# A change to a kernel

A Trainium2 kernel in Tile. Each change is traced through the code before it is run; then its result is given, and at the end why.

## The inputs

From the reference program:

~~~python
D_MODEL = 1024
BATCH = 1
SEQ = 512
DEPTH = 2
N_MIXERS = 2
RMS_EPS = 1e-6
ROPE_THETA = 10000.0
Q_BLOCK = 128
MAX_POS_OFFSET = 4096
DA_HEADS = 8
DA_QK_DIM = 64
DA_V_DIM = 2 * DA_QK_DIM
DA_WIDTH = DA_HEADS * DA_V_DIM
MLA_HEADS = 8
MLA_Q_LORA = 384
MLA_KV_LORA = 256
MLA_NOPE = 128
MLA_ROPE = 64
MLA_V = 128
MLA_WIDTH = MLA_HEADS * MLA_V
MLA_IN = MLA_Q_LORA + MLA_KV_LORA + MLA_ROPE + MLA_WIDTH
DEPTH_2 = 1
D_MIX = D_MODEL
HEAD_DIM = 64
D_ATTN = D_MIX // 2
N_HEADS = D_ATTN // HEAD_DIM
D_CONV = D_MIX - D_ATTN
D_IN = 3 * D_ATTN + 2 * D_CONV
CONV_WIDTH = 31
DILATED_BRANCHES = ((128, 1), (512, 4), (2048, 16))
ATTN_BLOCK = 128
N_GROUPS = 4
EXPERTS_PER_GROUP = 8
N_EXPERTS = N_GROUPS * EXPERTS_PER_GROUP
TOP_K_INNER = 2
D_EXPERT = D_MODEL // 2
MOE_BLOCK = 256
NORM_EPS = 1e-6
N_MOD = 6
_drawn_inputs = setup_inputs
def setup_inputs(seed=0):
    out = dict(first_inputs(seed))
    for name, value in second_inputs(seed + 1).items():
        if name != "x":
            out[name + "_2"] = value
    return out
def setup_inputs(seed=0):
    import zlib
    import numpy as np
    out = dict(_drawn_inputs(seed))
    spreads = {}
    factors = {'norm_g0': 4.371,
     'lam_q1': 4.156,
     'lam_k1': 5.876,
     'lam_q2': 8.0,
     'lam_k2': 8.0,
     'subln_g': 5.071,
     'ada_b1': 3.972,
     'norm_g1': 7.307,
     'q_a_norm_g': 8.0,
     'kv_a_norm_g': 6.588,
     'b_mod_2': 4.143,
     'g_norm1_2': 8.0,
     'conv_b_2': 8.0,
     'conv_ln_g_2': 8.0,
     'conv_ln_b_2': 8.0,
     'g_norm2_2': 4.768,
     'b_router_group_2': 5.712,
     'b_router_expert_2': 8.0}
    for name, (base, spread) in spreads.items():
        noise = np.random.default_rng([zlib.crc32(name.encode()), seed]).standard_normal(out[name].shape)
        drawn = base * np.exp(spread * noise) if base else spread * noise
        out[name] = __import__('jax').numpy.asarray(drawn.astype(out[name].dtype))
    for name, factor in factors.items():
        out[name] = (out[name] * factor).astype(out[name].dtype)
    return out
~~~

## The kernel

This version passes the check below. Parts that the changes do not touch are left out, as marked.

~~~python
import math
from contextlib import ExitStack
import numpy as np
import concourse.bass as bass
import concourse.tile as tile
from concourse import mybir
from concourse._compat import with_exitstack
from concourse.masks import make_identity
F32 = mybir.dt.float32
F32R = mybir.dt.float32r
I32 = mybir.dt.int32
AF = mybir.ActivationFunctionType
# ... lines 13 to 15 left out
P = 128
D = 1024
S = 512
KT = D // P
TT = S // P
# ... lines 21 to 33 left out
def packed_constants():
# ... lines 35 to 46 left out
    for j in range(2):
        for i in range(TT):
            k[:, K_AID + 4 * j + i] = j * S + i * P + np.arange(P) + 1
    half = 32
    inv = np.power(10000.0, -np.arange(half) / half).astype(np.float32)
    k[:, K_INV] = np.tile(inv, 4)
    for i in range(8):
        k[np.arange(P), K_DIAG + i * P + np.arange(P)] = -8.0 * 2.0 ** -(i + 1)
    return k
class Block:
    def __init__(self, ctx, tc, I, out):
        self.tc, self.nc, self.I, self.out = tc, tc.nc, I, out
        self.const = ctx.enter_context(tc.tile_pool(name="const", bufs=1))
        self.ps = ctx.enter_context(tc.tile_pool(name="ps", bufs=1, space=PSUM))
        self.dram = ctx.enter_context(tc.tile_pool(name="dram", bufs=1, space=bass.MemoryType.DRAM))
        self.later = []
# ... lines 63 to 69 stand in the diff
        self.win = [mybir.EngineType.Activation, mybir.EngineType.DVE]
    def bank(self, tag, bufs):
        return self.ps.tile([P, 512], F32, tag=tag, bufs=bufs, name="ps_" + tag)
    def mm(self):
        return self.bank("mm", 4)
    def sc(self):
        return self.bank("sc", 2)
    def tp(self):
        return self.bank("tp", 1)
    def pv(self):
        return self.bank("pv", 1)
    def ring(self):
        self.nring += 1
        more = self.wr2 is not None and self.nring % (self.nraw + 4) >= self.nraw
        pool, bufs = (self.wr2, 4) if more else (self.wr, self.nraw)
        return pool.tile([P, 1024], F32, tag="raw", name="raw", bufs=bufs)
    def load_raw(self, src):
        dims = list(src.shape[1:])
        raw = self.ring()
# ... lines 89 to 98 left out
    def split_w(self, raw, perm=None):
        nc = self.nc
        kt, n = raw.shape[1:]
        hi = self.wr.tile([P, 512], F32R, tag="hi", name="hi")[:, :kt * n].rearrange("p (k n) -> p k n", k=kt)
        lo = self.wr.tile([P, 512], F32R, tag="lo", name="lo")[:, :kt * n].rearrange("p (k n) -> p k n", k=kt)
        if perm is None:
            nc.scalar.copy(hi, raw)
            nc.gpsimd.tensor_tensor(lo, raw, hi, op=ALU.subtract)
        else:
            m, t, i = perm
            r = raw.rearrange("p k (m t i) -> p k m t i", m=m, t=t)
            for j in range(t):
                f = lambda x: x[:, :, j * m * i:(j + 1) * m * i].rearrange("p k (m i) -> p k m i", m=m)
                nc.scalar.copy(f(hi), r[:, :, :, j])
                nc.gpsimd.tensor_tensor(f(lo), r[:, :, :, j], f(hi), op=ALU.subtract)
        return hi, lo
    def weights(self, src, perm=None, seen=None):
        kt = src.shape[1]
        n = int(np.prod(src.shape[2:]))
        big, small = max(1, 1024 // n), max(1, 512 // n)
        for k0 in range(0, kt, big):
            kb = min(big, kt - k0)
            raw = self.load_raw(src[:, k0:k0 + kb])
            for k1 in range(0, kb, small):
# ... lines 123 to 125 left out
                hi, lo = self.split_w(raw[:, k1:k1 + kn, :], perm)
                yield k0 + k1, kn, hi, lo
    def proj_f(self, tiles, src, rhs, perm=None, seen=None):
        nc = self.nc
        kt = src.shape[1]
        w = int(np.prod(src.shape[2:])) // len(tiles)
        for k0, kn, hi, lo in self.weights(src, perm, seen):
            for i, t in enumerate(tiles):
                for k in range(kn):
                    rh, rl = rhs(k0 + k)
                    wh, wl = hi[:, k, i * w:(i + 1) * w], lo[:, k, i * w:(i + 1) * w]
                    first, last = k0 + k == 0, k0 + k == kt - 1
# ... lines 138 to 141 left out
    def scaled(self, pool, A):
        nc = self.nc
        hh = pool.tile([P, KT, S], F32R, tag="hh", name="xh")
        hl = pool.tile([P, KT, S], F32R, tag="hl", name="xl")
# ... lines 146 to 150 left out
    def proj_x(self, src, rhs, B):
# ... lines 152 to 160 left out
        self.drain(self.proj_f(t, src, rhs, seen=seen))
# ... lines 162 to 164 left out
    def proj_t(self, tiles, src, lhs):
        nc = self.nc
        kt = src.shape[1]
        for t in tiles:
            nc.tensor.matmul(t, self.zrow[:, 0:P], self.zrow, start=True, stop=True)
        for k0, kn, hi, lo in self.weights(src):
            for tt in range(TT):
                o = tiles[tt // 2][:, (tt % 2) * 256:(tt % 2) * 256 + 256]
                for k in range(kn):
                    xh, xl = lhs(k0 + k)
                    xh, xl = xh[:, tt * P:(tt + 1) * P], xl[:, tt * P:(tt + 1) * P]
                    wh, wl = hi[:, k, :], lo[:, k, :]
# ... lines 177 to 180 left out
    def acc_t(self, tiles, wts, kt, lhs):
        nc = self.nc
        for tt in range(TT):
            o = tiles[tt // 2][:, (tt % 2) * 256:(tt % 2) * 256 + 256]
            for k in range(kt):
                xh, xl = lhs(k)
                xh, xl = xh[:, tt * P:(tt + 1) * P], xl[:, tt * P:(tt + 1) * P]
                wh, wl = wts(k)
# ... lines 189 to 192 left out
    def split_x(self, hi, lo, src, lo_eng=None):
        nc = self.nc
        nc.scalar.copy(hi, src)
        (lo_eng or nc.vector).tensor_tensor(lo, src, hi, op=ALU.subtract)
    def split_p(self, hi, lo, src, parts=None):
# ... lines 198 to 202 left out
    def setup(self):
        nc, I, const = self.nc, self.I, self.const
        self.ident = const.tile([P, P], F32, name="ident")
# ... lines 206 to 214 left out
        self.silu = [const.tile([P, KT], F32, name=f"silu{i}") for i in range(2)]
        def columns(pool, names, dma, name):
            rows = []
            prow = pool.tile([P, P], F32, name=name)
            at = 0
# ... lines 220 to 321 left out
    def square(self, acc, t, scale=1.0, tag="acc0", bufs=1, add=None, sq=None):
# ... lines 323 to 330 left out
        (add or nc.vector).tensor_tensor(acc, acc, sq, op=ALU.add)
# ... lines 332 to 334 left out
        for i, acc in enumerate(accs):
# ... lines 336 to 341 left out
    def rstd(self, acc, n, eps=EPS, sums=None):
        V = self.nc.vector
# ... lines 344 to 354 left out
        for tt in range(TT):
# ... lines 356 to 359 left out
        V = self.nc.vector
# ... lines 361 to 366 left out
        for _ in range(3):
# ... lines 368 to 371 left out
    def make_h(self, pool, src, rstd, A, B):
        h, steps = self.h_steps(pool, src, rstd, A, B)
        self.drain(steps)
        return h
    def h_steps(self, pool, src, rstd, A, B):
        nc = self.nc
        hh = pool.tile([P, KT, S], F32R, tag="hh", name="hh")
        hl = pool.tile([P, KT, S], F32R, tag="hl", name="hl")
        def steps():
# ... lines 381 to 388 left out
    def rope(self, a, b, rows, pool, twice=False):
# ... lines 390 to 400 left out
        hl = pool.tile([P, 3, 1024], F32R, tag="rhl", name="rhl", bufs=1)
# ... lines 402 to 417 left out
        for kt in range(nk):
# ... lines 419 to 421 left out
    def residual(self, parts, src, gate, x, done=None, early=False, last=None):
        nc = self.nc
        def product(t, w, rhs, ks, start, stop):
            for f2 in range(2):
                for k in ks:
                    rh, rl = rhs(k)
                    wh, wl = (a[:, k, f2 * P:(f2 + 1) * P] for a in w)
                    nc.tensor.matmul(t[f2], wh, rh, start=start and k == ks[0], stop=False)
                    nc.tensor.matmul(t[f2], wh, rl, start=False, stop=False)
                    nc.tensor.matmul(t[f2], wl, rh, start=False, stop=stop and k == ks[-1])
# ... lines 432 to 445 left out
        for half in range(2):
# ... lines 447 to 471 left out
        I = self.I
# ... lines 473 to 480 left out
    def drain(*gens):
        for g in gens:
            for _ in g:
                pass
# ... lines 485 to 498 left out
        while name not in self.mods:
# ... lines 500 to 502 left out
        for _ in range(n):
# ... lines 504 to 512 left out
        for _ in steps:
# ... lines 514 to 527 left out
    def layer0(self):
        nc, tc, I = self.nc, self.tc, self.I
        w = I["w_in0"].rearrange("(k p) f -> p k f", p=P)
        with tc.tile_pool(name="da", bufs=1) as pl, tc.tile_pool(name="dar", bufs=2) as pr:
            units = [{} for _ in range(4)]
            h = self.first_unit(units[0], w, pl, pr)
            with tc.tile_pool(name="sp", bufs=1, side="right") as self.sp:
                self.drain(self.more)
# ... lines 536 to 545 left out
            A = self.affine(self.col["norm_g1"], self.mod("ada1")[:, 8:16], "A1")
# ... lines 547 to 552 left out
        self.acc = [None] if scale is None else [None, None]
# ... lines 554 to 567 left out
    def x_norm(self, out):
        self.drain(out)
# ... lines 570 to 574 left out
        self.rx = self.tmp.tile([P, 512], F32, tag="on", name="rx", bufs=1)
# ... lines 576 to 589 left out
    def da_rope(self, U, part, t, pr):
        hl = self.rope(t[0], t[1], P, pr, twice=(part == 1))
# ... lines 592 to 601 left out
    def first_unit(self, U, w, pl, pr):
        nc, I = self.nc, self.I
        V = nc.vector
        ada = self.const.tile([P, 16], F32, name="ada0")
        A = self.const.tile([P, KT], F32, name="A0")
# ... lines 607 to 609 left out
        h, steps = self.h_steps(pl, self.xT, self.rstd0, A, ada)
# ... lines 611 to 615 left out
        rows = {}
# ... lines 617 to 650 left out
        for j in range(4):
# ... lines 652 to 657 left out
            for part in range(2):
                hi, lo = self.split_w(rqk[:, :, 256 * part:256 * part + 256], (4, 2, 32))
                for i in range(2):
                    for k in range(2):
                        rh, rl = h(2 * j + k)
                        wh, wl = hi[:, k, i * P:(i + 1) * P], lo[:, k, i * P:(i + 1) * P]
                        t, first, last = qk[part][i], j + k == 0, 2 * j + k == KT - 1
# ... lines 665 to 667 left out
            hi, lo = self.split_w(rv[:, j % 2 * 2:j % 2 * 2 + 2, :])
            for tt in range(TT):
                o = vt[tt // 2][:, (tt % 2) * 256:(tt % 2) * 256 + 256]
                for k in range(2):
                    xh, xl = (x[:, tt * P:(tt + 1) * P] for x in h(2 * j + k))
                    wh, wl = hi[:, k, :], lo[:, k, :]
# ... lines 674 to 693 left out
        for kt in range(4):
# ... lines 695 to 698 left out
    def da_att(self, U, u, pl, pr):
# ... lines 700 to 732 left out
        def finish(i):
# ... lines 734 to 743 left out
            if qt == 3:
                o = out["o"]
                on = self.tmp.tile([P, 512], F32, tag="on", name="on", bufs=1)
                acc = self.square(None, o, tag="acc1")
                y = []
                def norm():
                    y.append(self.rstd(acc, 128, sums=sums[hd]))
                    self.drain(U["z"])
                    nc.vector.scalar_tensor_tensor(on, o, self.subg, U["zs"][:, hd, :], op0=ALU.mult, op1=ALU.mult)
                def gated():
                    nc.vector.tensor_tensor(on, on, self.rspread(y[0]), op=ALU.mult)
                    self.split_x(oh[:, hd, :], ol[:, hd, :], on)
# ... lines 756 to 764 left out
    def layer1(self):
        nc, tc, I = self.nc, self.tc, self.I
        w = I["w_in1"].rearrange("(k p) f -> p k f", p=P)
        self.phase = 1
        with tc.tile_pool(name="la", bufs=1) as pl:
# ... lines 770 to 775 left out
            rr = rope.enter_context(tc.tile_pool(name="lrope", bufs=2, side="right"))
            with tc.tile_pool(name="lraw", bufs=1) as pr:
                for name, c0, n, g in (("c", 384, 2, "kv_a_norm_g"), ("q", 0, 3, "q_a_norm_g")):
# ... lines 779 to 786 left out
                    for i in range(0, n if name == "q" else 0, 2):
                        m = min(2, n - i)
                        t = [self.mm() for _ in range(m)]
                        self.drain(self.proj_f(t, w[:, :, c0 + i * P:c0 + (i + m) * P], h))
# ... lines 791 to 794 left out
                    if name == "q":
                        t = self.mm()
                        self.drain(self.proj_f([t], w[:, :, 640:704], h))
# ... lines 798 to 809 left out
                    if name == "q":
# ... lines 811 to 813 left out
                        self.drain(units[0]["z"])
                    lat[name] = lambda k, lh=lh, ll=ll: (lh[:, k, :], ll[:, k, :])
            with ExitStack() as st:
                prs = [st.enter_context(tc.tile_pool(name="lar0", bufs=1))]
                for g in range(2):
                    a, b = self.mm(), self.mm()
                    self.drain(self.proj_f([a, b], wq[:, :, 4 * g:4 * g + 4, 128:192], lat["q"], perm=(4, 2, 32)))
                    hl = self.rope(a, b, P, rr)
                    for m in range(4):
                        self.move_q(qps[:, 4 * g + m, :], hl[32 * m:32 * m + 32])
                self.drain(self.la_proj(units[0], 0, lat, pl, prs[0]))
                self.pull_mods(2)
                rope.close()
                prs.append(st.enter_context(tc.tile_pool(name="lar1", bufs=1)))
# ... lines 828 to 838 left out
                self.drain(self.la_out(units[3], 3, self.x_done(None, self.col["final_norm_g"], prs[0])))
    def la_proj(self, U, hp, lat, pl, pr):
        nc, I = self.nc, self.I
# ... lines 842 to 870 left out
    def la_att(self, U, hp, kps, pl, pr):
# ... lines 872 to 898 left out
        def finish(i):
# ... lines 900 to 909 left out
            if qt == 3:
                self.drain(U["z"])
                on = self.tmp.tile([P, 512], F32, tag="on", name="on", bufs=1)
# ... lines 913 to 917 left out
    def block2(self):
        nc, tc, I = self.nc, self.tc, self.I
        w = I["w_in_2"][0].rearrange("(k p) f -> p k f", p=P)
        wo = I["w_out_2"][0]
        V = nc.vector
# ... lines 923 to 930 left out
        rx = self.tmp.tile([P, 512], F32, tag="on", name="rx", bufs=1)
        nc.scalar.copy(rx, self.rspread(y12))
        A = self.affine(self.col["g_norm1_2"], self.mod("mod0")[:, 8:16], "A2")
        V.tensor_tensor(A, A, g, op=ALU.mult)
        hp = self.hp
        with tc.tile_pool(name="dl", bufs=1) as pl, tc.tile_pool(name="dlr", bufs=2) as pr:
# ... lines 937 to 957 left out
            self.drain(self.conv_in(0, y, w, h, pl, pr))
            for c in (1, 2, 3):
                self.mix(self.conv_in(c, y, w, h, pl, pr), 2.6)
                self.drain(conv[c - 1])
# ... lines 962 to 975 left out
            self.drain(conv)
# ... lines 977 to 980 left out
            parts = [(0, lambda k: (oh[:, k, :], ol[:, k, :]))]
# ... lines 982 to 1003 left out
        for _ in att:
# ... lines 1005 to 1034 left out
        acc = self.mm()
# ... lines 1036 to 1044 left out
        acc = self.mm()
# ... lines 1046 to 1058 left out
        yh = pl.tile([P, 8, 512], F32R, tag="hh", name="yh")
        yl = pl.tile([P, 8, 512], F32R, tag="hl", name="yl")
# ... lines 1061 to 1065 left out
            th = self.tmp.tile([P, 512], F32, tag="on", name="th", bufs=1)
# ... lines 1067 to 1080 left out
    def dl_qk(self, U, j, w, h, pl, pr):
# ... lines 1082 to 1084 left out
        for part in range(2):
            t = self.mm()
            yield from self.proj_f([t], w[:, :, part * 512 + j * P:part * 512 + j * P + P], h)
            hl = pr.tile([P, 3, 512], F32R, tag="dhl", name="dhl")
# ... lines 1089 to 1098 left out
    def dl_att(self, U, j, o_parts, pr, dist, cnt, diag):
# ... lines 1100 to 1125 left out
        def finish(i):
# ... lines 1127 to 1135 left out
            self.transpose_p(pp.pop(i), nk, ph[:, :nk, qc], pq[:, :nk, qc])
            if qt % 2:
                for kt in range(nk):
                    q0 = P if kt == qt else 0
                    oc = o[:, qt // 2 * 256 + q0:qt // 2 * 256 + 256]
                    a, b = vh[:, kt, :], vl[:, kt, :]
                    nc.tensor.matmul(oc, a, ph[:, kt, q0:], start=(kt == 0), stop=False)
                    nc.tensor.matmul(oc, a, pq[:, kt, q0:], start=False, stop=False)
                    nc.tensor.matmul(oc, b, ph[:, kt, q0:], start=False, stop=(kt == qt))
            if qt == 3:
                r = slice(64 * m, 64 * m + 64)
                self.split_x(oh[r], ol[r], o[r, :])
        yield from self.pipeline(8, score, soft, finish)
    def router_weights(self, pl):
        nc, I, const = self.nc, self.I, self.const
        self.A3 = self.affine(self.col["g_norm2_2"], self.mod("mod2")[:, 0:8], "A3")
        wr = pl.tile([P, 2, KT, 36], F32, name="wrt")
# ... lines 1153 to 1158 left out
        col = lambda c: c.unsqueeze(2).broadcast_to([P, KT, 36])
        nc.vector.tensor_tensor(wb, w, col(self.mod("mod1")[:, 8:16]), op=ALU.mult)
        nc.vector.tensor_tensor(w, w, col(self.A3), op=ALU.mult)
        t = self.tp()
        for k in range(KT):
            nc.tensor.matmul(t[:, 0:36], self.ones[1], wb[:, k, :], start=(k == 0), stop=(k == KT - 1))
        nc.vector.tensor_tensor(self.lb, self.lb, t[:, 0:36], op=ALU.add)
        self.lw = w
    def logits(self, k):
        nc = self.nc
        if k == 0:
            self.lg = self.sc()
            nc.tensor.matmul(self.lg, self.zrow[:, 0:P], self.zrow, start=True, stop=True)
        for tt in range(TT):
            nc.tensor.matmul(self.lg[:, tt * 36:tt * 36 + 36], self.xT[:, k, tt * P:(tt + 1) * P], self.lw[:, k, :],
                             start=False, stop=(k == KT - 1), skip_group_check=True)
    def route(self, pl, rp):
        nc, const = self.nc, self.const
        V = nc.vector
# ... lines 1178 to 1192 stand in the diff
            n[0] += 1
            return pool.tile(shape, F32, name=f"r{n[0]}")
        def bc(a, shape):
            return a.broadcast_to(shape)
        T3 = [P, TT, 32]
        L = new([P, TT, 36], pl)
        V.tensor_tensor(L, self.lg[:, :TT * 36].rearrange("p (t f) -> p t f", t=TT), bc(y.unsqueeze(2), [P, TT, 36]),
                        op=ALU.mult)
        V.tensor_tensor(L, L, bc(self.lb.unsqueeze(1), [P, TT, 36]), op=ALU.add)
        G, E = L[:, :, 0:4], L[:, :, 4:36]
        def first_max(src, w, oh):
            m, b, eq = new([P, TT], pl), new([P, TT], pl), new([P, TT, w])
# ... lines 1205 to 1211 left out
        gm, _ = first_max(G, 4, og)
        off = new([P, TT, 4])
        V.tensor_scalar(off, og, 1.0, HUGE, op0=ALU.subtract, op1=ALU.mult)
# ... lines 1215 to 1231 left out
        pp = self.sc()
# ... lines 1233 to 1238 left out
        V.reduce_sum(rk, t4, axis=AX.X)
        V.tensor_scalar(rb, rk, 63.5, 1.0 / 128.0, op0=ALU.subtract, op1=ALU.mult)
        V.tensor_scalar(rb, rb, MAGIC, None, op0=ALU.add)
        V.tensor_scalar(rb, rb, MAGIC, None, op0=ALU.subtract)
# ... lines 1243 to 1258 left out
    def slots_of(self, rp, bc, K, R):
        nc, V = self.nc, self.nc.vector
        G, gm, m, b, oh, C, ls, rk = (R[x] for x in ("G", "gm", "m", "b", "oh", "C", "ls", "rk"))
        n = [0]
        def new(shape):
            n[0] += 1
            return rp.tile(shape, F32, name=f"s{n[0]}")
# ... lines 1266 to 1269 left out
        V.tensor_tensor(gd, G, bc(gm.unsqueeze(2), [P, TT, 4]), op=ALU.subtract)
        nc.scalar.activation(gd, gd, AF.Exp)
        V.reduce_sum(pg, gd, axis=AX.X)
        V.reciprocal(pg, pg)
        e2 = new([P, TT])
        V.tensor_tensor(e2, m[1], m[0], op=ALU.subtract)
        nc.scalar.activation(e2, e2, AF.Exp)
        r = new([P, TT])
        V.tensor_scalar(r, e2, 1.0, None, op0=ALU.add)
# ... lines 1279 to 1315 left out
        V.tensor_tensor(b7, i7, bc(end.unsqueeze(1), [1, 7, 32]), op=ALU.is_lt)
        V.tensor_tensor(a7, a7, b7, op=ALU.mult)
# ... lines 1318 to 1320 left out
        V.tensor_scalar(b7, i7, 128.0, 128.0, op0=ALU.mult, op1=ALU.add)
        V.tensor_tensor(b7, b7, bc(s32.unsqueeze(1), [1, 7, 32]), op=ALU.add)
        V.tensor_tensor(b7, b7, a7, op=ALU.mult)
# ... lines 1324 to 1338 left out
        pos, ov, an, sl, blk = (new([P, 2, TT]) for _ in range(5))
        V.tensor_tensor(pos, rk, st, op=ALU.subtract)
        tiles_over(ov, pos, [P, 2, TT])
        V.scalar_tensor_tensor(sl, ov, -128.0, pos, op0=ALU.mult, op1=ALU.add)
        V.tensor_scalar(an, ov, 0.0, None, op0=ALU.is_gt)
        V.tensor_tensor(bs, bs, ov, op=ALU.add)
        V.tensor_tensor(bs, bs, eid, op=ALU.subtract)
        V.scalar_tensor_tensor(bs, bs, 31.0, an, op0=ALU.add, op1=ALU.mult)
        V.tensor_tensor(blk, eid, bs, op=ALU.add)
        tb = self.sc()
        for j in range(2):
            os_ = rp.tile([P, TT, P], F32, tag="os", name="os", bufs=1)
            V.tensor_tensor(os_, bc(K(K_IOTA, 128).unsqueeze(1), [P, TT, P]), bc(sl[:, j, :].unsqueeze(2), [P, TT, P]),
                            op=ALU.is_equal)
            obk = rp.tile([P, TT, 40], F32, tag="obk", name="obk", bufs=1)
            V.tensor_tensor(obk, bc(K(K_IOTA, 40).unsqueeze(1), [P, TT, 40]),
                            bc(blk[:, j, :].unsqueeze(2), [P, TT, 40]), op=ALU.is_equal)
            vals = rp.tile([P, TT, 2, 40], F32, tag="vals", name="vals", bufs=1)
# ... lines 1357 to 1361 left out
        V.tensor_copy(self.slot_w, tb[:, 40:80])
        em_ = new([P, 40])
        V.tensor_scalar(em_, tb[:, 0:40], 0.0, 65536.0, op0=ALU.is_equal, op1=ALU.mult)
        V.scalar_tensor_tensor(self.slots, tb[:, 0:40], -1.0, em_, op0=ALU.add, op1=ALU.add)
    def h2_rows(self, y):
        nc = self.nc
        rp = self.right.enter_context(self.tc.tile_pool(name="rt0", bufs=1, side="right"))
        dg = rp.tile([P, KT, P], F32, name="dga")
        for k in range(KT):
            nc.scalar.activation(dg[:, k, :], self.ident, AF.Copy, scale=self.A3[:, k:k + 1])
        brow = rp.tile([P, D], F32, name="brow")
        self.row(brow, self.mod("mod1")[:, 8:16])
        for tt in range(TT):
            ht = rp.tile([P, D], F32, tag="htok", name="htok", bufs=4)
            for f in range(2):
                t = self.mm()
                for k in range(4):
                    nc.tensor.matmul(t[:, k * P:(k + 1) * P], self.xT[:, 4 * f + k, tt * P:(tt + 1) * P],
                                     dg[:, 4 * f + k, :], start=True, stop=True)
                fs = slice(f * 512, f * 512 + 512)
                if f and tt < 2:
                    nc.vector.scalar_tensor_tensor(ht[:, fs], t, y[:, tt:tt + 1], brow[:, fs], op0=ALU.mult, op1=ALU.add)
                else:
# ... lines 1385 to 1398 stand in the diff
        plan = [(0, c) for c in ("g0", "u0", "g1", "u1")]
        for e in range(32):
            nxt = [] if e == 31 else [(e + 1, c) for c in ("g0", "u0", "g1", "u1")]
            if e == 30:
                plan += nxt + [(e, "d0"), (e, "d1")]
            else:
                plan += nxt[0:2] + [(e, "d0")] + nxt[2:3] + [(e, "d1")] + nxt[3:4]
        with tc.tile_pool(name="moe", bufs=1) as pl, ExitStack() as st:
            self.mraw = [st.enter_context(tc.tile_pool(name="mraw", bufs=1))]
            self.loaded, self.split = {}, {}
            def stream():
# ... lines 1410 to 1412 left out
            self.loads = stream()
            next(out)
            for _ in range(self.npre):
                next(self.loads)
            self.drain(out)
# ... lines 1418 to 1423 left out
            self.gt2 = pl.tile([P, D], F32, name="gt2")
            self.mhl = st.enter_context(tc.tile_pool(name="mhl", bufs=self.nmhl))
            with tc.tile_pool(name="rt", bufs=1) as rp:
                rest = self.route(pl, rp)
                self.split = {(0, "g0"): list(self.halves(0, "g0"))}
                for _ in range(self.nmraw[0] - self.npre):
                    next(self.loads)
                self.right.close()
            pr = st.enter_context(tc.tile_pool(name="moeh", bufs=1, side="right"))
            hs = pr.tile([P, KT, 2 * S + P], F32, name="hs", bufs=1)
            self.mraw.append(st.enter_context(tc.tile_pool(name="mraw2", bufs=1)))
            with tc.tile_pool(name="moer", bufs=2) as pr:
                self.mr, self.late = pr, {}
                rows = self.sort_rows(hs, pl, pr)
                next(rows)
                nc.gpsimd.memset(hs[:, :, 2 * S:], 0.0)
                cur = self.gate_up(0, hs[:, :, 0:P], pr)
                with tc.tile_pool(name="rl", bufs=1, side="right") as rp:
                    rest(rp)
                for _ in cur[0]:
# ... lines 1444 to 1477 stand in the diff
        raw = self.raw_tile(self.nload % sum(self.nmraw) >= self.nmraw[0])
# ... lines 1479 to 1485 stand in the diff
        hi = self.mhl.tile([P, 1024], F32R, tag="hi", name="mhi")
        lo = self.mhl.tile([P, 1024], F32R, tag="lo", name="mlo")
        hi = hi.rearrange("p (k n) -> p k n", k=raw.shape[1])
        lo = lo.rearrange("p (k n) -> p k n", k=raw.shape[1])
        nc.scalar.copy(hi, raw)
        nc.vector.tensor_tensor(lo, raw, hi, op=ALU.subtract)
        return hi, lo
    def chunk(self, e, c):
        while (e, c) not in self.loaded:
            next(self.loads)
        return self.loaded.pop((e, c))
    def sort_rows(self, hs, pl, pr):
        nc = self.nc
        def gather(b, gx):
            nc.gpsimd.indirect_dma_start(out=gx, out_offset=None, in_=self.h2d[:, :],
                                         in_offset=bass.IndirectOffsetOnAxis(ap=self.order[:, b:b + 1], axis=0),
                                         bounds_check=S - 1, oob_is_err=False)
        def turn(b, gx):
# ... lines 1504 to 1511 stand in the diff
        gx = {}
        def get(b):
            if b < 2 or b > 5:
                gx[b] = pl.tile([P, D], F32, tag="y", name="gx", bufs=2)
            elif b < 4:
                gx[b] = raw[:, b % 2 * D:b % 2 * D + D]
            else:
                g = pr.tile([P, KT, P], F32R, tag=("gh", "gl")[b % 2], name="gx")
                gx[b] = g.rearrange("p k s -> p (k s)").bitcast(F32)
            gather(b, gx[b])
        raw = self.raw_tile(1)
        for b in range(6):
            get(b)
        for b in range(8):
            turn(b, gx.pop(b))
            if b < 2:
                get(b + 6)
            yield
    def halves(self, e, c):
        if (e, c) in self.split:
            yield from self.split.pop((e, c))
        elif e == "v":
# ... lines 1534 to 1542 stand in the diff
            k = raw.shape[1] // 2
            for half in range(2):
                yield self.split_m(raw[:, k * half:k * half + k, :])
    def gate_up(self, e, win, pr):
        nc = self.nc
        gh = pr.tile([P, KT, P], F32R, tag="gh", name="gh")
        gl = pr.tile([P, KT, P], F32R, tag="gl", name="gl")
        self.split_x(gh, gl, win)
        acc = [self.mm(), self.mm()]
        def steps():
            for c in ("g0", "u0", "g1", "u1"):
                a = acc[c[0] == "u"]
                for half, (hi, lo) in enumerate(self.halves(e, c)):
                    for k in range(2):
                        kt = 4 * int(c[1]) + 2 * half + k
                        nc.tensor.matmul(a, gh[:, kt, :], hi[:, k, :], start=(kt == 0), stop=False)
                        nc.tensor.matmul(a, gl[:, kt, :], hi[:, k, :], start=False, stop=False)
                        nc.tensor.matmul(a, gh[:, kt, :], lo[:, k, :], start=False, stop=(kt == KT - 1))
                    yield
        return steps(), acc
    def hidden(self, acc, sw, pr):
        hid = pr.tile([P, 512], F32, tag="hid", name="hid", bufs=1)
        self.nc.scalar.activation(hid, acc[0], AF.Silu)
        self.nc.vector.scalar_tensor_tensor(hid, hid, sw, acc[1], op0=ALU.mult, op1=ALU.mult)
        return hid
    def hidden_t(self, hid, pr, tags=("hdh", "hdl"), n=4):
# ... lines 1569 to 1575 stand in the diff
    def down(self, e, h, slot, pr):
        nc = self.nc
        hh, hl = h
        acc = [self.sc(), self.sc()]
        for c in ("d0", "d1"):
            for k, (hi, lo) in enumerate(self.halves(e, c)):
                kt = 2 * int(c[1]) + k
                for f in range(2):
                    wh, wl = hi[:, 0, f * 512:f * 512 + 512], lo[:, 0, f * 512:f * 512 + 512]
                    nc.tensor.matmul(acc[f], hh[:, kt, :], wh, start=(kt == 0), stop=False)
# ... lines 1586 to 1591 stand in the diff
            if e == 31:
                self.add_sums(0)
            yh, yl = (self.mr.tile([P, KT, P], F32R, tag=t, name=t).rearrange("p k s -> p (k s)") for t in ("gh", "gl"))
            for f, fs in enumerate(halves):
                nc.vector.tensor_tensor(y[:, fs], acc[f], self.gt2[:, fs], op=ALU.mult)
                self.split_x(yh[:, fs], yl[:, fs], y[:, fs])
            self.late[e] = yh, yl
            if e == 31:
                self.add_sums(1)
# ... lines 1601 to 1607 stand in the diff
    def row(self, dst, col):
        nc = self.nc
        for half in range(2):
            t = self.mm()
            for k in range(4):
                c = 4 * half + k
                nc.tensor.matmul(t[:, k * P:(k + 1) * P], col[:, c:c + 1].broadcast_to([P, P]), self.ident,
                                 start=True, stop=True)
            nc.scalar.copy(dst[:, half * 512:half * 512 + 512], t)
    def overflow(self, hs, pl, pr):
        nc, tc, I = self.nc, self.tc, self.I
        cur = pl.tile([P, 2, 8], F32, name="ovcur")
        nc.vector.tensor_copy(cur[:, 0, :], self.slots[:, 32:40])
        nc.vector.tensor_copy(cur[:, 1, :], self.slot_w[:, 32:40])
        own = pl.tile([1, 2, 8], I32, name="ovown")
        nc.vector.tensor_copy(own[:, 0, :], self.ov_e)
        nc.vector.tensor_copy(own[:, 1, :], self.starts[:, 32:40])
        nxt = pl.tile([P, 2, 8], F32, name="ovnxt")
        nown = pl.tile([1, 2, 8], I32, name="ovnown")
        it = pl.tile([P, 1], I32, name="ovit")
        total = nc.values_load(self.ov_e[0:1, 7:8], min_val=0, max_val=7)
        with tc.For_i(0, total, 1):
            e = nc.sync.value_load(own[0:1, 0, 0:1], min_val=0, max_val=31)
            r = nc.values_load(own[0:1, 1, 0:1], engines=self.win, min_val=0, max_val=2 * S)
            nc.vector.tensor_copy(it, cur[:, 0, 0:1])
            self.ov_w = {n: I[w][0, bass.ds(e, 1)][0] for n, w in
                         (("g", "w_exp_gate_2"), ("u", "w_exp_up_2"), ("d", "w_exp_down_2"))}
            steps, acc = self.gate_up("v", hs[:, :, bass.ds(r, P)], pr)
            self.drain(steps)
            hh = self.hidden_t(self.hidden(acc, cur[:, 1, 0:1], pr), pr)
            self.drain(self.down("v", hh, it, pl))
            nc.vector.tensor_copy(nxt[:, :, 0:7], cur[:, :, 1:8])
            nc.vector.tensor_copy(cur[:, :, 0:7], nxt[:, :, 0:7])
# ... lines 1641 to 1656 stand in the diff
    def final(self, pl):
        nc = self.nc
        V = nc.vector
        halves = [slice(f * 512, f * 512 + 512) for f in range(2)]
        ss = pl.tile([P, TT, 2], F32, name="fss")
        banks = [self.mm, self.mm, self.mm, self.mm, self.tp, self.pv, self.sc, self.sc]
        total = []
# ... lines 1664 to 1670 stand in the diff
                for i, y in enumerate(self.late[e]):
                    nc.tensor.matmul(total[2 * tt + f], self.to_tok[e][:, tt, :], y[:, fs], start=False,
                                     stop=(e == LATE[-1] and i == 1))
        def squares(tt):
            for f, fs in enumerate(halves):
                nc.scalar.activation(self.ys[tt][:, 1, fs], total[2 * tt + f], AF.Square, accum_out=ss[:, tt, f:f + 1])
        def finish(t0):
            v = pl.tile([P, 2], F32, name=f"fv{t0}")
            V.tensor_tensor(v, ss[:, t0:t0 + 2, 0], ss[:, t0:t0 + 2, 1], op=ALU.add)
            V.tensor_scalar(v, v, 1.0 / D, EPS, op0=ALU.mult, op1=ALU.add)
            r = self.rsqrt(v, 2, f"f{t0}", pl)
            for tt in (t0, t0 + 1):
                for f, fs in enumerate(halves):
                    o = self.ys[tt][:, 0, fs]
                    V.scalar_tensor_tensor(o, total[2 * tt + f], r[:, tt - t0:tt - t0 + 1], self.gfin[:, fs],
                                           op0=ALU.mult, op1=ALU.mult)
                    nc.sync.dma_start(self.out[0, tt * P:(tt + 1) * P, fs], o)
        begin(0)
        rows(0, LATE[0])
        rows(0, LATE[1])
# ... lines 1691 to 1693 left out
        rows(1, LATE[0])
        rows(1, LATE[1])
        squares(1)
        begin(2)
        rows(2, LATE[0])
        rows(2, LATE[1])
# ... lines 1700 to 1703 left out
        rows(3, LATE[0])
        rows(3, LATE[1])
        squares(3)
        finish(2)
    def token_map(self, pl):
        nc, V = self.nc, self.nc.vector
        self.to_tok = {}
        z = pl.tile([P, D], F32, tag="y", name="zero", bufs=2)
        nc.gpsimd.memset(z, 0.0)
        iota = self.kc[:, K_IOTA - K_TRI:K_IOTA - K_TRI + P]
        for e in LATE:
            s = pl.tile([P, 2], F32, name=f"tm{e}")
            V.tensor_copy(s[:, 0:1], self.slots[:, e:e + 1])
            V.tensor_scalar(s[:, 1:2], s[:, 0:1], float(S), -float(S), op0=ALU.is_ge, op1=ALU.mult)
# ... lines 1718 to 1725 left out
    def run(self):
        tc = self.tc
        self.right = ExitStack()
        with self.right, tc.tile_pool(name="tiny", bufs=4) as self.tiny:
            xp = self.right.enter_context(tc.tile_pool(name="xt", bufs=1, side="right"))
            self.tmp = self.right.enter_context(tc.tile_pool(name="tmp", bufs=2, side="right"))
            self.xT = xp.tile([P, KT, S], F32, name="xT")
            self.md = self.right.enter_context(tc.tile_pool(name="md", bufs=1, side="right"))
            with ExitStack() as self.right2:
                self.experts(self.dense())
    def start(self):
        nc, I = self.nc, self.I
# ... lines 1738 to 1740 left out
        for tt in range(TT):
# ... lines 1742 to 1748 left out
        for tt in range(TT):
            for f in range(2):
                fs = slice(f * 512, f * 512 + 512)
# ... lines 1752 to 1761 left out
        self.rstd0 = self.tmp.tile([P, 512], F32, tag="on", name="rstd0", bufs=1)
        nc.vector.tensor_copy(self.rstd0, r)
    def dense(self):
# ... lines 1765 to 1767 left out
        with tc.tile_pool(name="rope", bufs=1) as self.rp, tc.tile_pool(name="wr", bufs=3) as self.wr:
            with tc.tile_pool(name="wr2", bufs=1) as self.wr2:
                with tc.tile_pool(name="sp", bufs=1, side="right") as self.sp:
# ... lines 1771 to 1789 left out
    arrays, I = {}, {}
# ... lines 1791 to 1793 left out
        I[name] = nc.dram_tensor(f"in_{name}_dram", a.shape, mybir.dt.from_np(a.dtype), kind="ExternalInput").ap()
# ... lines 1795 to 1802 left out
~~~

## The check

Each version is built for the chip and then run in the instruction-level simulator with its race detector on. The run must end, and the outputs must be finite and agree with the reference within bounds. A version can fail by a data race, a semaphore race, a deadlock, NaN or inf, wrong values, a read of memory that it has not written, or a refusal by the build. The simulator fills memory that was never written with NaN and refuses most reads of bytes that still belong to an earlier tile. Tile gives a tile its slot at its first write; tiles of one tag take their slots in the order in which the code first writes them, while other ready work may be reordered; a deadlock over slots is found when the kernel is built.

## Change 1, to the kernel above

~~~diff
--- before.py
+++ after.py
@@ -63,7 +63,7 @@
         self.phase = 0
         self.wr2, self.nring = None, 0
         self.mods = {}
-        self.nmraw, self.npre, self.nmhl, self.nload = (8, 1), 7, 3, 0
+        self.nmraw, self.npre, self.nmhl, self.nload = (8, 1), 7, 4, 0
         self.p0, self.m0, self.r0 = (4.0, 5.0, 4.8, 1.2), (1.3, 0.7, 0.9, 0.31), (0.35, 0.25, 0.2, 0.0)
         self.p1, self.m1, self.r1 = (2.8, 3.2, 5.8, 2.2), (0.9, 1.2, 1.3, 0.8), (0.35, 0.4, 0.35, 0.02)
         self.p2, self.m2 = (3.2, 1.8, 1.6, 0.0), (1.0, 1.1)
@@ -1178,15 +1178,15 @@
         K = lambda a, n: self.kc[:, a - K_TRI:a - K_TRI + n]
         self.h2d = self.dram.tile([S, D], F32, name="h2d")
         self.yd = self.dram.tile([2 * S, D], F32, name="yd")
-        self.xtok = pl.tile([P, TT, D], F32, name="xtok")
+        self.xd = self.dram.tile([S, D], F32, name="xd")
         self.order = const.tile([P, 8], I32, name="order")
         self.starts = const.tile([1, 40], I32, name="starts")
         self.slots = const.tile([P, 40], I32, name="slots")
         self.slot_w = const.tile([P, 40], F32, name="slotw")
         self.ov_e = const.tile([1, 8], I32, name="ove")
         y = self.y3
-        self.h2_rows(y)
-        self.x_rows()
+        rp0 = self.h2_rows(y)
+        self.x_rows(rp0)
         self.row(self.gt2, self.mod("mod2")[:, 8:16])
         n = [0]
         def new(shape, pool=rp):
@@ -1385,14 +1385,17 @@
                     nc.scalar.activation(ht[:, fs], t, AF.Copy, scale=y[:, tt:tt + 1])
                     nc.gpsimd.tensor_tensor(ht[:, fs], ht[:, fs], brow[:, fs], op=ALU.add)
             nc.sync.dma_start(self.h2d[tt * P:(tt + 1) * P, :], ht)
-    def x_rows(self):
+        return rp
+    def x_rows(self, rp):
         nc = self.nc
         for tt in range(TT):
+            xt = rp.tile([P, D], F32, tag="htok", name="xtok", bufs=4)
             for half in range(2):
                 t = self.mm()
                 for k in range(4):
                     nc.tensor.transpose(t[:, k * P:(k + 1) * P], self.xT[:, 4 * half + k, tt * P:(tt + 1) * P], self.ident)
-                nc.scalar.copy(self.xtok[:, tt, half * 512:half * 512 + 512], t)
+                nc.scalar.copy(xt[:, half * 512:half * 512 + 512], t)
+            nc.sync.dma_start(self.xd[tt * P:(tt + 1) * P, :], xt)
     def experts(self, out):
         nc, tc, I = self.nc, self.tc, self.I
         names = {"g": "w_exp_gate_2", "u": "w_exp_up_2", "d": "w_exp_down_2"}
@@ -1444,34 +1447,118 @@
                     next(rows, None)
                 self.drain(rows)
                 self.token_map(pl)
-                for e in range(32):
-                    if e == 6:
-                        for _ in range(3):
-                            next(self.loads)
-                        self.overflow(hs, pl, pr)
-                    if e == 31:
-                        self.drain(self.loads)
-                        self.load_sums()
-                    hid = self.hidden(cur[1], self.slot_w[:, e:e + 1], pr) if e < 31 else None
-                    nxt = None
-                    if e < 31:
-                        r = nc.values_load(self.starts[0:1, e + 1:e + 2], engines=self.win, min_val=0, max_val=2 * S)
-                        nxt = self.gate_up(e + 1, hs[:, :, bass.ds(r, P)], pr)
-                    more = iter(nxt[0] if nxt else ())
-                    next(more, None)
-                    next(more, None)
-                    hh = self.hidden_t(hid, pr) if e < 31 else last
-                    next(more, None)
-                    next(more, None)
-                    if e == 30:
-                        self.drain(more)
-                        last = self.hidden_t(self.hidden(nxt[1], self.slot_w[:, 31:32], pr), pr, ("gh", "gl"), KT)
-                    for _ in self.down(e, hh, self.slots[:, e:e + 1], pl):
-                        next(more, None)
-                    self.drain(more)
-                    cur = nxt
+                self.stream_experts(cur[1], hs, pl, pr)
                 self.final(pl)
             st.close()
+    def pin(self):
+        bb = self.nc.cur_bb
+        if self.pinned[0] is not bb:
+            self.pinned = [bb, len(bb.bb.instructions), {}]
+            return
+        _, at, last = self.pinned
+        traced = bb.bb.instructions
+        for ins in traced[at:]:
+            if ins.engine in (mybir.EngineType.PE, mybir.EngineType.Activation, mybir.EngineType.DVE):
+                if ins.engine in last:
+                    self.tc.add_manual_dep(ins, last[ins.engine].name, mybir.DependencyInfo(
+                        mybir.DependencyClass.NoSync, mybir.DependencyReason.DATA), reason="program order")
+                last[ins.engine] = ins
+        self.pinned[1] = len(traced)
+    def stream_experts(self, acc, hs, pl, pr):
+        nc = self.nc
+        self.pinned = [None, 0, {}]
+        rows, accs, hid, hdt, dacc = {}, {0: acc}, {}, {}, {}
+        chunks = {"g": ("g0", "u0", "g1", "u1"), "d": ("d0", "d1")}
+        def window(e):
+            r = nc.values_load(self.starts[0:1, e:e + 1], engines=self.win, min_val=0, max_val=2 * S)
+            gh = pr.tile([P, KT, P], F32R, tag="gh", name="gh")
+            gl = pr.tile([P, KT, P], F32R, tag="gl", name="gl")
+            self.split_x(gh, gl, hs[:, :, bass.ds(r, P)])
+            rows[e] = gh, gl
+        def silu(e):
+            hid[e] = pr.tile([P, 512], F32, tag="hid", name="hid", bufs=1)
+            nc.scalar.activation(hid[e], accs[e][0], AF.Silu)
+        def gated(e):
+            if e not in hid:
+                silu(e)
+            nc.vector.scalar_tensor_tensor(hid[e], hid[e], self.slot_w[:, e:e + 1], accs.pop(e)[1], op0=ALU.mult,
+                                           op1=ALU.mult)
+        def turn(e):
+            t = hdt[e] = self.tp()
+            for k in range(4):
+                nc.tensor.transpose(t[:, k * P:(k + 1) * P], hid[e].rearrange("t (p k) -> t k p", k=4)[:, k, :],
+                                    self.ident)
+        def parts(e):
+            tags, n = (("gh", "gl"), KT) if e == 31 else (("hdh", "hdl"), 4)
+            hh, hl = (pr.tile([P, n, P], F32R, tag=t, name=t, bufs=2 if n == KT else 1)[:, 0:4, :] for t in tags)
+            self.split_x(hh, hl, hdt[e].rearrange("p (k s) -> p k s", k=4))
+            hdt[e] = hh, hl
+        def step(kind, e, j):
+            def mms(hi, lo):
+                if kind == "g":
+                    if j == 0:
+                        accs[e] = [self.mm(), self.mm()]
+                    gh, gl = rows[e]
+                    a = accs[e][chunks["g"][j // 2][0] == "u"]
+                    for k in range(2):
+                        kt = 4 * (j // 4) + 2 * (j % 2) + k
+                        nc.tensor.matmul(a, gh[:, kt, :], hi[:, k, :], start=(kt == 0), stop=False)
+                        nc.tensor.matmul(a, gl[:, kt, :], hi[:, k, :], start=False, stop=False)
+                        nc.tensor.matmul(a, gh[:, kt, :], lo[:, k, :], start=False, stop=(kt == KT - 1))
+                else:
+                    if j == 0:
+                        dacc[e] = [self.sc(), self.sc()]
+                    hh, hl = hdt[e]
+                    for f in range(2):
+                        wh, wl = hi[:, 0, f * 512:f * 512 + 512], lo[:, 0, f * 512:f * 512 + 512]
+                        nc.tensor.matmul(dacc[e][f], hh[:, j, :], wh, start=(j == 0), stop=False)
+                        nc.tensor.matmul(dacc[e][f], hl[:, j, :], wh, start=False, stop=False)
+                        nc.tensor.matmul(dacc[e][f], hh[:, j, :], wl, start=False, stop=(j == 3))
+            return (e, chunks[kind][j // 2], j % 2), mms
+        def run(prog):
+            steps = [x[0] for x in prog if not callable(x)]
+            made, taken, at = [], {}, 0
+            for x in prog:
+                if callable(x):
+                    x()
+                else:
+                    while at < len(steps) and at < steps.index(x[0]) + self.nmhl:
+                        e, c, half = steps[at]
+                        if half == 0:
+                            taken[e, c] = self.chunk(e, c)
+                        raw = taken.pop((e, c)) if half else taken[e, c]
+                        k = raw.shape[1] // 2
+                        made.append(self.split_m(raw[:, k * half:k * half + k, :]))
+                        del raw
+                        at += 1
+                        self.pin()
+                    x[1](*made.pop(0))
+                self.pin()
+        def period(e):
+            g = lambda j: step("g", e + 1, j)
+            d = lambda j: step("d", e, j)
+            prog = [lambda: gated(e), g(0), g(1), lambda: turn(e), g(2), lambda: parts(e), g(3)]
+            if e < 30:
+                prog += [d(0), g(4), lambda: window(e + 2), d(1), g(5), lambda: silu(e + 1), d(2), g(6), d(3),
+                         lambda: self.product(e, dacc.pop(e), pl), g(7)]
+                return prog
+            f = lambda j: step("d", 31, j)
+            return prog + [g(4), g(5), lambda: silu(31), g(6), g(7), self.load_sums, d(0), lambda: gated(31), d(1), lambda: turn(31), d(2),
+                           lambda: parts(31), d(3), f(0), self.load_x, lambda: self.product(30, dacc.pop(30), pl), f(1), f(2), f(3),
+                           lambda: self.product(31, dacc.pop(31), pl)]
+        window(1)
+        prog = []
+        for e in range(6):
+            prog += period(e)
+        run(prog)
+        for _ in range(3):
+            next(self.loads)
+        self.overflow(hs, pl, pr)
+        prog = []
+        for e in range(6, 30):
+            prog += period(e)
+        prog += period(30)
+        run(prog)
     def raw_tile(self, i):
         return self.mraw[i].tile([P, 2048], F32, tag="raw", name="mraw", bufs=self.nmraw[i])
     def load_m(self, w, c):
@@ -1479,7 +1566,7 @@
         self.nload += 1
         k, i = (2, int(c[1])) if c[0] == "d" else (4, int(c[1]))
         raw = raw.rearrange("p (k n) -> p k n", k=k)
-        self.nc.sync.dma_start(raw, w[i * k * P:(i + 1) * k * P, :].rearrange("(k p) f -> p k f", p=P))
+        self.nc.sync.dma_start(raw, w.rearrange("(p k) f -> p k f", p=P)[:, i * k:(i + 1) * k, :])
         return raw
     def split_m(self, raw):
         nc = self.nc
@@ -1504,8 +1591,8 @@
             for half in range(2):
                 t = self.tp() if half else self.pv()
                 for k in range(4):
-                    nc.tensor.transpose(t[:, k * P:(k + 1) * P], gx[:, (4 * half + k) * P:(4 * half + k + 1) * P],
-                                        self.ident)
+                    nc.tensor.transpose(t[:, k * P:(k + 1) * P],
+                                        gx.rearrange("t (p k) -> t k p", k=KT)[:, 4 * half + k, :], self.ident)
                 dst = hs[:, 4 * half:4 * half + 4, b * P:(b + 1) * P]
                 tv = t.rearrange("p (k s) -> p k s", k=4)
                 (nc.scalar.copy if half else nc.vector.tensor_copy)(dst, tv)
@@ -1534,9 +1621,9 @@
             for half in range(2):
                 raw = self.mhl.tile([P, 1024], F32R, tag="hi", name="vraw").bitcast(F32)
                 k = 1 if c[0] == "d" else 2
-                r = (2 * int(c[1]) + half) * k * P
+                r = (2 * int(c[1]) + half) * k
                 raw = raw.rearrange("p (k n) -> p k n", k=k)
-                self.nc.sync.dma_start(raw, self.ov_w[c[0]][r:r + k * P, :].rearrange("(k p) f -> p k f", p=P))
+                self.nc.sync.dma_start(raw, self.ov_w[c[0]].rearrange("(p k) f -> p k f", p=P)[:, r:r + k, :])
                 yield self.split_m(raw)
         else:
             raw = self.chunk(e, c)
@@ -1569,7 +1656,7 @@
         nc = self.nc
         t = self.tp()
         for k in range(4):
-            nc.tensor.transpose(t[:, k * P:(k + 1) * P], hid[:, k * P:(k + 1) * P], self.ident)
+            nc.tensor.transpose(t[:, k * P:(k + 1) * P], hid.rearrange("t (p k) -> t k p", k=4)[:, k, :], self.ident)
         hh, hl = (pr.tile([P, n, P], F32R, tag=t, name=t, bufs=2 if n == KT else 1)[:, 0:4, :] for t in tags)
         self.split_x(hh, hl, t.rearrange("p (k s) -> p k s", k=4))
         return hh, hl
@@ -1586,6 +1673,9 @@
                     nc.tensor.matmul(acc[f], hl[:, kt, :], wh, start=False, stop=False)
                     nc.tensor.matmul(acc[f], hh[:, kt, :], wl, start=False, stop=(kt == 3))
                 yield
+        self.product(e, acc, pr, slot)
+    def product(self, e, acc, pr, slot=None):
+        nc = self.nc
         y = pr.tile([P, D], F32, tag="y", name="y", bufs=2)
         halves = [slice(f * 512, f * 512 + 512) for f in range(2)]
         if e in LATE:
@@ -1601,7 +1691,7 @@
             return
         for f, fs in enumerate(halves):
             nc.scalar.copy(y[:, fs], acc[f])
-        self.scatter(slot, y)
+        self.scatter(self.slots[:, e:e + 1] if slot is None else slot, y)
     def scatter(self, slot, y):
         self.nc.gpsimd.indirect_dma_start(out=self.yd[:, :], out_offset=bass.IndirectOffsetOnAxis(ap=slot, axis=0),
                                           in_=y, in_offset=None, bounds_check=2 * S - 1, oob_is_err=False)
@@ -1641,16 +1731,23 @@
             nc.vector.tensor_copy(nown[:, :, 0:7], own[:, :, 1:8])
             nc.vector.tensor_copy(own[:, :, 0:7], nown[:, :, 0:7])
     def load_sums(self):
+        self.drain(self.loads)
         self.ys = []
         for tt in range(TT):
             y = self.raw_tile(0).rearrange("p (j f) -> p j f", j=2)
             for j in range(2):
                 self.nc.sync.dma_start(y[:, j], self.yd[j * S + tt * P:j * S + (tt + 1) * P, :])
             self.ys.append(y)
+    def load_x(self):
+        self.xtok = []
+        for t in (0, 2):
+            x = self.raw_tile(0).rearrange("p (j f) -> p j f", j=2)
+            self.nc.sync.dma_start(x, self.xd[t * P:(t + 2) * P, :].rearrange("(j p) f -> p j f", p=P))
+            self.xtok += [x[:, 0], x[:, 1]]
         self.gfin = self.raw_tile(0)[:, 0:D]
         self.nc.sync.dma_start(self.gfin, self.I["g_final_2"].unsqueeze(0).broadcast_to([P, D]))
     def add_sums(self, tt):
-        V, y, x = self.nc.vector, self.ys[tt], self.xtok[:, tt, :]
+        V, y, x = self.nc.vector, self.ys[tt], self.xtok[tt]
         V.tensor_tensor(y[:, 0], y[:, 0], y[:, 1], op=ALU.add)
         V.tensor_tensor(y[:, 0], y[:, 0], self.gt2, op=ALU.mult)
         V.tensor_tensor(x, x, y[:, 0], op=ALU.add)
@@ -1664,7 +1761,7 @@
         def begin(tt):
             for fs in halves:
                 t = banks.pop(0)()
-                nc.tensor.matmul(t, self.ident, self.xtok[:, tt, fs], start=True, stop=False)
+                nc.tensor.matmul(t, self.ident, self.xtok[tt][:, fs], start=True, stop=False)
                 total.append(t)
         def rows(tt, e):
             for f, fs in enumerate(halves):
~~~

### Trace

1. The hunks in order.
 - `nmhl` 3→4: pool `mhl`, tags `hi`/`lo`.
 - `route`: SBUF `xtok` becomes DRAM `xd`; `h2_rows` returns its pool.
 - `x_rows`: tag `htok` (4 slots) and a DMA to `xd`.
 - `experts`: the 32-trip loop becomes `stream_experts`, with `pin`, `window`, `silu`, `gated`, `turn`, `parts`, `step`, `run`, `period`. Tags are `gh`, `gl`, `hid`, `hdh`, `hdl`, `hi`, `lo`, `mm`, `sc`, `tp`, `y`, `raw`.
 - `load_m`, `turn` in `sort_rows`, the `"v"` branch of `halves` and `hidden_t`: index order (k p) becomes (p k).
 - `down` is split into `down` and `product`.
 - `load_sums` drains the loads; `load_x` is new; `add_sums` and `begin` index a list.

2. Space. `hi` and `lo` are 1024·4 = 4 KiB each, so a fourth slot adds 8 KiB per partition. `xtok` in `pl` was 4·1024·4 = 16 KiB and is gone. Usage in those pools falls, so this closes.

3. Index order. Gate rows become d = 8p+k, with `[:, i*k:(i+1)*k, :]` and k=4, i in 0..1. The activations follow: `gx.rearrange("t (p k) -> t k p", k=KT)[:, 4 * half + k, :]` puts d = 8p+k at partition p, plane k. Down uses d = 4p+k in both `load_m` and `hid[e].rearrange("t (p k) -> t k p", k=4)`. In the `"v"` branch a gate piece starts at r = (2i+half)·2, giving 0, 2, 4, 6 of 8, and a down piece at 0..3 of 4. The contraction is permuted equally on both operands. Values agree.

4. `xd`. `x_rows` writes all four 128-row blocks, each after both halves of `xt` are copied. `load_x` reads `xd[t*P:(t+2)*P]` for t = 0 and 2 into [P,2,1024], so the shapes match. `self.xtok` has four entries before `product(31)` calls `add_sums(0)`, because `self.load_x` stands earlier in the program. `load_sums` precedes it too. Both sides go through a DRAM tile whose dependencies are tracked.

5. Chunk order. The plan per expert is g0, u0 (e+1), d0 (e), g1, d1, u1. `period` first touches g(0)=g0, g(2)=u0, d(0)=d0, g(4)=g1, d(2)=d1, g(6)=u1: the same order. For e=30 it is g0, u0, g1, u1, d0, d1, then expert 31's d0, d1, which also matches. In `step`, kt = 4(j//4)+2(j%2)+k: j=0 gives 0,1; j=5 gives 6,7 of g1; j=7 gives 6,7 of u1. The starts and stops are right.

6. Split lookahead. With `at < index + 4`, before step s is consumed the splits up to s+3 are made. Split s+3 takes the slot of step s-1, whose matmuls are already traced. Four slots suffice, and the chain made by `pin` does not close a cycle here.

7. Does f(0) hang in period 30? It takes two `sc` tiles while `dacc[30]` is unread, and there are 2 `sc` slots. f(0)'s matmul waits for `product(30)`'s DVE multiplies. Those follow, on DVE, only the splits up to f(3), and f(3)'s `lo` slot comes from d(3), ahead of f(0) on PE. Nothing in `product(30)` needs f(0). PE merely stalls, so there is no cycle.

8. `gh` at the end, with 2 slots: window(30) in A, window(31) in B, `parts(31)` in A, `product(30)` in B after g(7), `product(31)` in A after f(3). Each predecessor's readers stand earlier, so this closes.

9. Raw slots at the end. There are 32·6 = 192 chunks; the last three in `mraw[0]` are chunks 189 to 191. After them come 4 `ys`, 2 `x` and 1 `gfin`, which is 7 tiles for 8 slots. They reuse slots of chunks whose splits are all made by the time f(0) is traced. No cycle shows.

10. The overflow boundary. Formerly the call stood at the top of trip e=6, before `hid = self.hidden(...)`, so no `hid` tile was live. Now the order is `run(prog)` for periods 0..5, then three loads, then `self.overflow(hs, pl, pr)`, then periods 6..30. What is live across it?
 - `accs[6]`: 2 of 4 `mm` banks. The overflow's `gate_up` takes the other two.
 - `rows[7]`: period 5 runs `window(e + 2)` = window(7), holding one of two `gh`/`gl` slots. window(6) was finished by period 5's g(7), so one slot is left for `"v"`.
 - `hid[6]`: period 5 has 5 < 30, so its program contains `lambda: silu(e + 1)`, which is silu(6).

11. Following `hid[6]`. silu(6) does `hid[e] = pr.tile([P, 512], F32, tag="hid", name="hid", bufs=1)` and writes it with `nc.scalar.activation(hid[e], accs[e][0], AF.Silu)`. It takes the only slot after turn(5) has released `hid[5]`. Its remaining accessors are gated(6), which finds 6 in `hid` and multiplies in place, and turn(6), which transposes it. Both are the opening entries of `period(6)`, traced after `overflow` returns.

12. Inside `overflow`, the body of `with tc.For_i(0, total, 1):` calls `self.hidden(acc, cur[:, 1, 0:1], pr)`. That is `pr.tile([P, 512], F32, tag="hid", name="hid", bufs=1)` followed by a Silu write. Is `pr` the same pool? `stream_experts(cur[1], hs, pl, pr)` receives the `moer` pool and passes it on unchanged, so the tag and its single slot are the same.

13. Can the slot free first? The loop body's tile needs its slot at its first write. The slot is released when all accessors of `hid[6]` are done, turn(6) among them. Those belong to the code after the loop. Could gated(6) and turn(6) be moved ahead of the loop? turn(6) first writes a `tp` tile, and `hidden_t` in the loop body first writes an earlier one; tiles of one tag are first written in the order of the code, so turn(6) stays behind the loop. A run-time `total` of 0 does not help either, since the body is still scheduled at build. The body's write waits for turn(6), and turn(6) has to come after the whole loop, body included.

14. The first boundary against steady state. In periods 0..4, silu(e+1) follows turn(e), which releases the slot, and gated(e+1) follows with no other `hid` tile between. So only the overflow breaks the chain. In period 30, silu(31) follows turn(30) and closes. The `hdh`/`hdl` tags (1 slot) are free at the overflow: d(3) of expert 5 is past and parts(6) comes later. `tp` is free likewise.

15. Weighing. Index order, chunk order, the `xd` path and the tail slots all close. The `hid` slot does not: one buffer is held by `hid[6]` across the overflow loop while the loop body asks for it. This is independent of input and schedule, and a slot deadlock is found at build. The forecast is a deadlock over tag `hid`.

Verdict before the run: it deadlocks (chance of passing: 6 in 100).

### Result

The version deadlocked.

~~~text
DeadlockException: Deadlock detected!
Tile hid_11156 (needed by I-11021, BassTileLoopBlock from kernel.py::1719) is waiting for a slot of tag 'hid' (without tag= or offset=, a tile's tag is its name) of pool 'moer' (bufs=1); all of that tag's slots are held by hid_10956.
Tile mraw_11437 (needed by I-11438, InstDMACopy from kernel.py::1569) is waiting for a slot of tag 'raw' of pool 'mraw' (bufs=8); all of that tag's slots are held by mraw_10992, mraw_10994, mraw_10996, mraw_11268, mraw_11333, mraw_11367, mraw_11395, mraw_11420.
Tile mraw_11564 (needed by I-11565, InstDMACopy from kernel.py::1569) is waiting for a slot of tag 'raw' of pool 'mraw2' (bufs=1); all of that tag's slots are held by mraw_11306.
If the tiles on a line above must be live at the same time, raise bufs= for their tag or give some of them another tag.
  line 1896, in kernel: with tile.TileContext(nc) as tc:
~~~

## Trying a fix

Steps 10 to 13 found it: hid_10956 is the tile of silu(6), traced by period 5, and hid_11156 is the one that loop I-11021 needs. The mraw_11437 and mraw_11564 lines likely only follow. The silu(6) entry must move behind the overflow, where gated(6) already supplies it.

~~~diff
--- before.py
+++ after.py
@@ -1540,5 +1540,5 @@
             prog = [lambda: gated(e), g(0), g(1), lambda: turn(e), g(2), lambda: parts(e), g(3)]
             if e < 30:
-                prog += [d(0), g(4), lambda: window(e + 2), d(1), g(5), lambda: silu(e + 1), d(2), g(6), d(3),
+                prog += [d(0), g(4), lambda: window(e + 2), d(1), g(5), lambda: e == 5 or silu(e + 1), d(2), g(6), d(3),
                          lambda: self.product(e, dacc.pop(e), pl), g(7)]
                 return prog
~~~

Period 5 then leaves no `hid` tile live, and `gated(6)` traces the missing Silu after the loop. Across the loop `accs[6]` keeps two of four `mm` banks and `rows[7]` one of two `gh`/`gl` slots, so the body fits. The tail's raw, `sc` and `gh` slots also close by recount. The remaining risk is a fault behind the deadlock, in the pinned order or the new DRAM path; a pass is more likely. Chance of passing: 80 in 100.

The patched version passed the check.

The pass confirms that the early `silu(6)` was the fault and that both `mraw` lines only followed from it; the patched version was not run on a chip. The patch cures the fault. The only order that it changes is that the Silu of expert 6 now stands behind the overflow loop, and so no longer among the matmuls of period 5. A second buffer for `hid` is another place to mend, at 2 KiB per partition; that version was not run.

## Why change 1 failed

The rule that decides the case is that a tag with one slot can hold no tile across a loop whose body asks for another of that tag, since the slot is released only after all accessors. It comes from the notes on Tile and the message. Before the change the overflow stood at the top of trip 6, ahead of that trip's `self.hidden`, so the slot was free.

On a chip. The build stops while the instructions are being ordered, so no program exists and nothing reaches a chip.

The trace in hindsight. The forecast was right, and by the real cause: steps 10 to 13 decided it.



The patched version's pass bears out the conclusions of steps 7 to 9: no further deadlock shows at the tail.

To carry over. When a loop is reordered so that part of the next trip runs early, list the tiles live across any block left between trips, and check each tag's `bufs` against what that block allocates from the same pool.
